# A change to a kernel

A Trainium2 kernel in raw Bass. Each change is traced through the code before it is run; then its result is given, and at the end why.

## The inputs

From the reference program:

~~~python
D_MODEL = 2048
BATCH = 1
SEQ = 256
DEPTH = 1
GRID_W = 64
MIX_WIDTH = D_MODEL
CONV_WIDTH = MIX_WIDTH // 2
NA_HEADS = 16
NA_HEAD_DIM = (MIX_WIDTH - CONV_WIDTH) // NA_HEADS
NA_WIDTH = NA_HEADS * NA_HEAD_DIM
CONV_KERNEL = 31
WIN_ROWS_MAX = 8
WIN_COLS = 16
D_FF = 4 * D_MODEL
IN_COLS = 2 * CONV_WIDTH + 3 * NA_WIDTH
RMS_EPS = 1e-6
LN_EPS = 1e-5
NEG_INF = -1e30
MLA_HEADS = 16
Q_LORA = 512
KV_LORA = 512
QK_NOPE = 128
QK_ROPE = 64
V_HEAD = 128
QK_HEAD = QK_NOPE + QK_ROPE
ROPE_THETA = 10000.0
Q_BLOCK = 128
SGU_WIDTH = D_MODEL
SGU_GROUPS = 8
SGU_GROUP_DIM = SGU_WIDTH // SGU_GROUPS
CHUNK = 128
PEER_HEADS = 8
N_KEYS = 128
N_EXPERTS = N_KEYS * N_KEYS
PEER_TOPK = 16
KEY_DIM = 128
TOKEN_BLOCK = 128
EPS = 1e-6
OFF_CQ = Q_LORA
OFF_CKV = OFF_CQ + KV_LORA
OFF_KPE = OFF_CKV + QK_ROPE
OFF_SGU = OFF_KPE + 2 * SGU_WIDTH
IN_COLS_2 = OFF_SGU + 2 * D_MODEL
_drawn_inputs = setup_inputs
def setup_inputs(seed=0):
    out = dict(first_inputs(seed))
    for name, value in second_inputs(seed + 1).items():
        if name != "x":
            out[name + "_2"] = value
    return out
def setup_inputs(seed=0):
    import zlib
    import numpy as np
    out = dict(_drawn_inputs(seed))
    spreads = {}
    factors = {'b_dw': 3.148,
     'conv_ln_b': 4.581,
     'rpb': 6.706,
     'g_norm1_2': 2.685,
     'g_q_a_2': 8.0,
     'g_kv_a_2': 5.564,
     'sgu_ln_g_2': 5.312,
     'sgu_ln_b_2': 26.381,
     'b_spatial_2': 3.853,
     'b_gate_2': 22.818,
     'g_norm2_2': 8.0}
    for name, (base, spread) in spreads.items():
        noise = np.random.default_rng([zlib.crc32(name.encode()), seed]).standard_normal(out[name].shape)
        drawn = base * np.exp(spread * noise) if base else spread * noise
        out[name] = __import__('jax').numpy.asarray(drawn.astype(out[name].dtype))
    for name, factor in factors.items():
        out[name] = (out[name] * factor).astype(out[name].dtype)
    return out
~~~

## The kernel

This version passes the check below. Parts that the changes do not touch are left out, as marked.

~~~python
from contextlib import ExitStack
import concourse.bass as bass
import numpy as np
from concourse import mybir
F32 = mybir.dt.float32
F32R = mybir.dt.float32r
I32 = mybir.dt.int32
U32 = mybir.dt.uint32
U8 = mybir.dt.uint8
ACT = mybir.ActivationFunctionType
ALU = mybir.AluOpType
AX = mybir.AxisListType
P = 128
T = 256
NH = T // P
D = 2048
# ... lines 17 to 19 left out
TAPS = 31
PADT = T + TAPS - 1
HEADS, HD = 16, 64
GRID_W, WR, WC = 64, 8, 16
ROWS = T // GRID_W
FF = 4 * D
QUARTERS = FF // D
LORA, NOPE, ROPE, VH = 512, 128, 64, 128
QK = NOPE + ROPE
LC = LORA // P
GROUPS, GD = 8, 256
PH, NKEYS, TOPK = 8, 128, 16
PICKS = PH * TOPK
RING = 4
# ... lines 34 to 36 left out
C_ID, C_NA, C_CAUSAL, C_TRIL, C_FREQ, C_IOTA = 0, 128, 384, 512, 640, 672
C_KEPT = 688
C_ALL = 800
# ... lines 40 to 57 left out
    half = ROPE // 2
# ... lines 59 to 69 left out
        for instruction in instructions:
# ... lines 71 to 73 left out
class Core:
# ... lines 75 to 78 left out
        self.outs = 0
        self.ahead = 0
        self.paired = 0
# ... lines 82 to 87 left out
        self.small = sb("small", [P, 64])
        self.ring = sb("ring", [P, RING, 4, 512])
        self.wh = sb("wh", [P, 2, 4, 512], F32R)
        self.wl = sb("wl", [P, 2, 4, 512], F32R)
        self.x = sb("x", [P, NH, D])
        self.th = sb("th", [P, DC, T], F32R)
        self.tl = sb("tl", [P, DC, T], F32R)
        self.ps = ctx.enter_context(nc.psum_tensor("ps", [P, 8, 512], F32))
        self.landed = [sem(f"slab_landed{i}") for i in range(RING)]
        self.high_ready = sem("high_ready")
        self.low_ready = sem("low_ready")
        self.slabs_used = sem("slabs_used")
        self.outs_free = sem("outs_free")
        self.factor = self.small[:, 40:42]
        self.ident = self.const[:, C_ID:C_ID + P]
# ... lines 103 to 111 left out
    def v(self, name, chunk=0, n=1):
        return self.vec[:, VEC_AT[name] + chunk:VEC_AT[name] + chunk + n]
    def new(self, *names):
        self.stage += 1
        sems = [self.nc.alloc_semaphore(f"{n}_{self.stage}") for n in names]
        self.past += sems
        return sems
    def clear_semaphores(self):
        ids = sorted(int(s.num) for s in self.past)
        with self.nc.Block() as block:
            @block.gpsimd
            def _(pool):
                first = 0
                for n in range(1, len(ids) + 1):
                    if n == len(ids) or ids[n] != ids[n - 1] + 1:
                        pool.sem_clear(range(ids[first], ids[n - 1] + 1))
                        first = n
# ... lines 129 to 131 left out
    def load_slab(self, sp, dma, tile, i, first=False):
        if not first:
            sp.wait_ge(self.low_ready, (tile - 1) * (2 * RING) + (2 * i + 2))
        src = dma(i)
        if isinstance(src, tuple):
            for n in range(2):
                sp.dma_start(self.ring[:, i, :, n * T:(n + 1) * T], src[n]).then_inc(self.landed[i], 16)
            return
        sp.dma_start(self.ring[:, i, :, 0:src.shape[-1]], src).then_inc(self.landed[i], 16)
    def split_high(self, act, tile, i, w=512):
        act.wait_ge(self.landed[i], tile * 16 + (self.paired * 16 + 16))
# ... lines 143 to 148 stand in the diff
            self.nc.vector.tensor_tensor(self.wl[:, i % 2, two, 0:w], self.ring[:, i, two, 0:w],
                                         self.wh[:, i % 2, two, 0:w].bitcast(F32), ALU.subtract).then_inc(self.low_ready, 1)
    def multiply_slab(self, pe, tile, i, out, th, tl, chunk, start, stop, w=512, low_chunk=None):
        mm = self.nc.tensor.matmul
        low_chunk = chunk if low_chunk is None else low_chunk
        for k in range(4):
            if k % 2 == 0:
                pe.wait_ge(self.low_ready, tile * (2 * RING) + (2 * i + k // 2 + 1))
            for half in range(NH):
                hi = th[:, chunk + k, half * P:(half + 1) * P]
                lo = tl[:, low_chunk + k, half * P:(half + 1) * P]
                wh, wl = self.wh[:, i % 2, k, 0:w], self.wl[:, i % 2, k, 0:w]
                o = self.ps[:, out + half, 0:w]
                mm(o, hi, wh, start=start and k == 0, stop=False)
# ... lines 163 to 168 stand in the diff
        return rows[i, :, :, bass.ds(col, width)]
    return slab
def over_tiles(eng, n, body):
    body(0, 0)
    pairs = (n - 2) // 2
    if pairs > 1:
        with eng.Fori(0, pairs) as t:
# ... lines 176 to 182 left out
def dense(core, name, n, source, evacuate, nexts, w=512, dve_slab=None, before=None,
          act_tile=None, dve_tile=None, act_slab=None, pool_part=None, after_slab=None, pe_slab=None, block=None, p0=0):
    nc, base, outs = core.nc, core.tiles, core.outs
    split = core.ahead
    core.ahead = 1 if nexts is not None else 0
    next_w = nexts(0).shape[-1] if nexts is not None else 0
# ... lines 189 to 194 left out
        block = block or local.enter_context(nc.Block())
# ... lines 196 to 235 left out
            def read_out(t, parity):
                act.wait_ge(core.slabs_used, (t + base) * RING + (RING + 2))
                for half in range(NH):
                    evacuate(act, t, half, core.ps[:, 2 * (parity ^ p0) + half, 0:w]).then_inc(core.outs_free, 1)
# ... lines 240 to 291 left out
def rms_factor(nc, dve, step, ms, out, tmp, width, eps, mean_ready, rooted, k):
    nc.vector.tensor_scalar(ms, ms, 1.0 / width, eps, ALU.mult, ALU.add).then_inc(mean_ready, 1)
    dve.wait_ge(rooted, k)
    step(nc.vector.reciprocal(out, tmp))
    step(nc.vector.tensor_tensor(tmp, out, out, ALU.mult))
    step(nc.vector.tensor_tensor(tmp, tmp, ms, ALU.mult))
    step(nc.vector.tensor_scalar(tmp, tmp, -0.5, 1.5, ALU.mult, ALU.add))
    step(nc.vector.tensor_tensor(out, out, tmp, ALU.mult))
def newton_root(nc, step, ms, out, tmp):
    step(nc.vector.reciprocal(out, tmp))
    step(nc.vector.tensor_tensor(tmp, out, out, ALU.mult))
# ... lines 303 to 309 stand in the diff
    steps, mean_ready, rooted, x_ready, x_turned, x_high, x_low, x_sums = core.new(
        "dve_steps", "mean_ready", "rooted", "x_ready", "x_turned", "x_high", "x_low", "x_sums")
    parity = 0
    def bank(c):
        return core.ps[:, 4 + c % 4, 0:T]
    def gain(c):
        return core.v(gain_name, c)
    def cols(q):
        return slice(q * 512, (q + 1) * 512)
    if nexts is not None:
        @block.sync
        def _(sp):
            for i in range(RING):
                core.load_slab(sp, nexts, base + 1, i)
    @block.tensor
    def _(pe):
# ... lines 326 to 364 stand in the diff
                if q:
# ... lines 366 to 375 stand in the diff
            squares(q - 1)
# ... lines 377 to 385 stand in the diff
                evacuate(act, half, core.ps[:, 2 * parity + half, :]).then_inc(core.outs_free, 1)
    @block.vector
    def _(dve):
        step = Steps(dve, steps)
# ... lines 390 to 421 stand in the diff
def mlp_stage(core, block, w_up, w_down, gain_row, gains, total, gained, nexts, scratch, junk):
    nc, base, outs = core.nc, core.tiles - 1, core.outs - 1
    parts = core.small[:, 16:24]
    up_rows = w_up.rearrange("(s c p) n -> s p c n", c=4, p=P)
    down_rows = w_down.rearrange("(s c p) n -> s p c n", c=4, p=P)
    NT = D // 512
    done, core.ahead, LAST = RING + core.ahead, 1, QUARTERS - 1
# ... lines 429 to 431 left out
        return lambda i: down_rows[q * 4 + i, :, :, n * 512:(n + 1) * 512]
    with ExitStack() as local:
        core.local = local
# ... lines 435 to 440 stand in the diff
        def _(sp):
            sp.dma_start(gains[:], gain_row.partition_broadcast(P)).then_inc(gains_in, 16)
            def quarter(q, last):
                for n in range(1, NT):
                    for i in range(RING):
                        core.load_slab(sp, up(q, n), q * (2 * NT) + (base + n), i)
                for n in range(NT):
                    for i in range(RING):
                        core.load_slab(sp, down(q, n), q * (2 * NT) + (base + NT + n), i)
                for i in range(RING):
                    core.load_slab(sp, nexts if last else up(q + 1, 0), q * (2 * NT) + (base + 2 * NT), i)
# ... lines 452 to 455 left out
        def _(pe):
            def turn(q, n):
                pe.wait_ge(squared, q * (2 * NT) + 2 * n + 2)
                pe.wait_ge(f_low, q * (2 * NT) + 2 * n + 2)
                for half in range(NH):
                    for j in range(4):
# ... lines 462 to 481 stand in the diff
                tile = q * (2 * NT) + (base + n)
                act.wait_ge(core.slabs_used, tile * RING + (RING + 2))
                for half in range(NH):
                    nc.scalar.activation(relu[:, n % 2, half, :], core.ps[:, 2 * (n % 2) + half, :],
                                         ACT.Relu, scale=core.factor[:, half:half + 1]).then_inc(core.outs_free, 1)
            def high(q, n):
                for half in range(NH):
                    act.wait_ge(turned, q * (2 * NT) + 2 * n + half + 1)
                    nc.scalar.copy(fh[:, 4 * n:4 * n + 4, half * P:(half + 1) * P],
                                   core.ps[:, 4 + half, :].rearrange("p (j t) -> p j t", j=4)).then_inc(f_high, 1)
            def square(n):
                act.wait_ge(core.outs_free, (LAST * (2 * NT) + outs + NT + n) * 2 + 6)
                for half in range(NH):
                    if n:
                        act.wait_ge(summed, 2 * n - 1 + half)
                    nc.scalar.activation(junk[:, half, :], total[:, half, n * 512:(n + 1) * 512], ACT.Square,
                                         accum_out=parts[:, 4 * half + n:4 * half + n + 1]).then_inc(summed, 1)
            def quarter(q, done, last=False):
                for n in range(2 * NT):
                    for i in range(RING):
                        if n * RING + i >= done:
                            core.split_high(act, q * (2 * NT) + (base + n), i)
                        if i == 0 and 1 <= n <= NT:
                            read_out(q, n - 1)
                        if i == 2 and 1 <= n <= NT:
                            high(q, n - 1)
                        if last and i == 2 and n > NT:
                            square(n - 1 - NT)
            quarter(0, done)
            with act.Fori(1, LAST) as q:
                quarter(q, 0)
# ... lines 513 to 519 stand in the diff
            with pool.Fori(0, QUARTERS) as q:
                for n in range(NT):
                    pool.wait_ge(core.outs_free, (q * (2 * NT) + (outs + n)) * 2 + 6)
                    for half in range(NH):
                        r = relu[:, n % 2, half, :]
                        nc.gpsimd.tensor_tensor(square[:, n % 2, half, :], r, r, ALU.mult).then_inc(squared, 1)
        @block.vector
        def _(dve):
            nc.vector.memset(core.small[:, 62:63], 0.0).then_inc(f_low, 2)
            def read_out(q, n):
                tile = q * (2 * NT) + (base + NT + n)
                dve.wait_ge(core.slabs_used, tile * RING + (RING + 2))
                for half in range(NH):
                    o = total[:, half, n * 512:(n + 1) * 512]
                    nc.vector.tensor_tensor(o, core.ps[:, 2 * (n % 2) + half, :], o, ALU.add).then_inc(core.outs_free, 1)
            def low(q, n):
                for half in range(NH):
                    dve.wait_ge(f_high, q * (2 * NT) + 2 * n + half + 1)
                    o = (slice(None), slice(4 * n, 4 * n + 4), slice(half * P, (half + 1) * P))
                    nc.vector.tensor_tensor(fl[o], core.ps[:, 4 + half, :].rearrange("p (j t) -> p j t", j=4),
                                            fh[o].bitcast(F32), ALU.subtract).then_inc(f_low, 1)
            def scale(n):
                dve.wait_ge(core.outs_free, (LAST * (2 * NT) + outs + NT + n) * 2 + 6)
                for half in range(NH):
                    c = slice(n * 512, (n + 1) * 512)
                    nc.vector.tensor_tensor(gained[:, half, c], total[:, half, c], gains[:, c], ALU.mult).then_inc(scaled, 1)
# ... lines 546 to 550 left out
            def others(q, done=0, last=False):
                for n in range(1, 2 * NT):
                    for i in range(RING):
# ... lines 554 to 559 left out
                        if last and i == 1 and n > NT:
                            scale(n - 1 - NT)
            dve.wait_ge(cleared, 1)
            others(0, done)
            first_tile(1, 0)
            with dve.Fori(1, LAST) as q:
                others(q)
                first_tile(q + 1, q)
# ... lines 568 to 578 stand in the diff
    src = bass.AP(rpb.tensor, (WR - 1 + k - row) * (2 * WC - 1) + WC - GRID_W,
                  [[1, GRID_W], [(2 * WR - 1) * (2 * WC - 1), HEADS], [1, GRID_W]])
    dst = bias[r * GRID_W:(r + 1) * GRID_W, :, half, k * GRID_W:(k + 1) * GRID_W]
    sp.dma_start(dst, src).then_inc(biases_in[half], 16)
IN_TILES, MIX_TILES, PAIR_TILES = 10, 14, 8
EVEN_BY_ACT = 10
IN_SLABS, MIX_SLABS = IN_TILES * RING, MIX_TILES * RING
# ... lines 586 to 603 left out
def mixing_stage(core, block, ins, nexts, b):
    nc, base, outs, x = core.nc, core.tiles, core.outs, core.x
    w_in, w_out, rpb, gain_row = (ins[n][0] for n in ("w_in", "w_out", "rpb", "post_mix_g"))
    core.ahead = 1
    const_in, rows_in, taps_in, x_in, rows_turned, rows_copied, taps_turned, taps_copied = core.new(
        "const_in", "rows_in", "taps_in", "x_in", "rows_turned", "rows_copied", "taps_turned", "taps_copied")
    x_turned, x_high, x_low, x_sums, mean_ready, x_rooted, factored = core.new(
        "x_turned", "x_high", "x_low", "x_sums", "mean_ready", "x_rooted", "factor_steps")
    ms, tmp, x_parts = core.small[:, 0:2], core.small[:, 4:6], core.small[:, 24:32]
    scale, side = HD ** -0.5, (TAPS - 1) // 2
# ... lines 614 to 616 left out
    (mean, centred, squared, var, var_in, rooted, normed, sig, affine, silu, c_high, c_low, stat_steps) = core.new(
        "mean", "centred", "squared", "var", "var_in", "rooted", "normed", "sigmoid", "affine", "silu_ready", "conv_high",
        "conv_low", "stat_steps")
    (qk_turned, qk_laid, scored, masked, peaked, exps, inverted, evened, evened_act, probs_turned, probs_laid, mixed, a_high, a_low) = core.new(
# ... lines 621 to 626 stand in the diff
    taps_slabs = -(-len(work) // TAPS_EACH)
    laid_at = [TAPS_FROM + (2 * TAPS * (p + 1) - 1) // TAPS_EACH for p in range(CC // 2)]
    MEAN, VAR, ROOT = b.stat[:, 0, :], b.stat[:, 1, :], b.stat[:, 2, :]
    MIX_BANKS = (5, 4, 6, 7)
    def evacuated(t):
        return core.outs_free, (t + outs) * 2 + 6
    def used(t):
        return core.slabs_used, base * RING + last_mixing_slab(t) + 3
    def bank(t, half):
        return core.ps[:, 2 * (t % 2) + half, :]
# ... lines 637 to 640 left out
    def cols(t):
        return slice((t - IN_TILES) * 512, (t - IN_TILES + 1) * 512)
# ... lines 643 to 680 left out
        step = Steps(pool, windows_made)
# ... lines 682 to 693 left out
    def _(pe):
        mm, turn = nc.tensor.matmul, nc.tensor.transpose
# ... lines 696 to 779 left out
        def sum_squares():
            for c in range(CC):
                pe.wait_ge(squared, c // 4 + 1)
# ... lines 783 to 786 left out
        turn(core.ps[:, 0, 0:VEC_ROWS], b.vec_rows[:], core.ident[0:VEC_ROWS, 0:VEC_ROWS]).then_inc(rows_turned, 1)
        pe.wait_ge(x_in, 16)
        turn_x(0)
        for s in range(MIX_SLABS):
            t, r = mixing_slab(s)
            if r == 0:
                pe.wait_ge(core.outs_free, (t + outs) * 2 + 2)
            if s < RING:
                first_slab(s)
                if s == 1:
                    turn_taps()
                continue
            if s == RING:
# ... lines 800 to 805 stand in the diff
            if 23 <= s < 23 + HEADS:
                turn_probs(s - 23)
            if 21 <= s < 21 + HEADS:
# ... lines 809 to 818 left out
    def _(act):
        def x_high_part(q):
            act.wait_ge(rows_copied, 1)
            for c in range(4 * q, 4 * q + 4):
                act.wait_ge(x_turned, c + 1)
                nc.scalar.activation(core.th[:, c, :], x_bank(c), ACT.Copy, scale=x_gain(c)).then_inc(x_high, 1)
        def x_squares(q):
            for half in range(NH):
# ... lines 827 to 829 left out
                nc.scalar.activation(b.x_squares[:, n % 2, :], x[:, half, q * 512:(q + 1) * 512], ACT.Square,
                                     accum_out=x_parts[:, 4 * half + q:4 * half + q + 1]).then_inc(x_sums, 1)
# ... lines 832 to 839 left out
        def read_out(t):
# ... lines 841 to 843 left out
            for half in range(NH):
                f = core.factor[:, half:half + 1]
                if t < 4:
                    if t >= 2:
                        act.wait_ge(gated_turned, t - 1)
                    nc.scalar.activation(b.raw[:, t % 2, half, T:], bank(t, half)[:, T:], ACT.Sigmoid,
                                         scale=f).then_inc(gates_ready, 1)
# ... lines 851 to 899 left out
        def square(t, half):
            if t > IN_TILES or half == 0:
                act.wait_ge(summed, t - IN_TILES)
            n = 4 * half + t - IN_TILES
            return nc.scalar.activation(b.junk[:, half, :], bank(t, half), ACT.Square, accum_out=parts[:, n:n + 1])
        def sums(t):
            act.wait_ge(*used(t))
            if t > IN_TILES:
                act.wait_ge(core.outs_free, (t + outs) * 2 + 4)
            square(t, 1).then_inc(summed, 1)
            act.wait_ge(scaled, t - IN_TILES + 1)
            square(t, 0).then_inc(core.outs_free, 1)
        for s in range(MIX_SLABS):
# ... lines 913 to 938 left out
            if s == laid_at[-1] + 4:
                act.wait_ge(var_in, 1)
                nc.scalar.activation(ROOT, VAR, ACT.Sqrt).then_inc(rooted, 1)
# ... lines 942 to 950 left out
            if 41 <= s < 44:
                attended_high(s - 40)
            if s in (47, 49, 53):
# ... lines 954 to 960 stand in the diff
        def x_low_part(q):
            for c in range(4 * q, 4 * q + 4):
                dve.wait_ge(x_high, c + 1)
                nc.vector.scalar_tensor_tensor(out=core.tl[:, c, :], in0=x_bank(c), scalar=x_gain(c),
                                               in1=core.th[:, c, :].bitcast(F32), op0=ALU.mult,
                                               op1=ALU.subtract).then_inc(x_low, 1)
# ... lines 967 to 970 left out
        def x_factor():
# ... lines 972 to 974 left out
            nc.vector.tensor_scalar(ms, ms, 1.0 / D, 1e-6, ALU.mult, ALU.add).then_inc(mean_ready, 1)
            dve.wait_ge(x_rooted, 1)
            newton_root(nc, step, ms, core.factor, tmp)
        nc.vector.memset(core.small[:, 8:9], 0.0).then_inc(core.slabs_used, 2)
# ... lines 979 to 1060 left out
        def branch_scale(t):
            if t == IN_TILES:
                dve.wait_ge(gains_in, 16)
            dve.wait_ge(*used(t))
            tt(b.mix[:, 0, cols(t)], bank(t, 0), b.gains[:, cols(t)], ALU.mult).then_inc(scaled, 1)
            dve.wait_ge(summed, t - IN_TILES + 1)
            tt(b.mix[:, 1, cols(t)], bank(t, 1), b.gains[:, cols(t)], ALU.mult).then_inc(core.outs_free, 1)
        for s in range(MIX_SLABS):
# ... lines 1069 to 1100 left out
                attended_low(0)
            if 41 <= s < 44:
                attended_low(s - 40)
# ... lines 1104 to 1113 stand in the diff
    step(tt(t2, x2, sin, ALU.mult))
    step(tt(x1, x1, cos, ALU.mult))
    step(tt(x2, x2, cos, ALU.mult))
    step(tt(x1, x1, t2, ALU.subtract))
    step(tt(x2, x2, t1, ALU.add))
def latent_hooks(core, lat, ch, cl, kr, cos, sin, positions, junk, few):
# ... lines 1120 to 1126 left out
    outs = core.outs
# ... lines 1128 to 1135 left out
    ms, rf, tmp = core.small[:, 0:4], core.small[:, 4:8], core.small[:, 8:12]
    freq = core.const[:, C_FREQ:C_FREQ + 32]
    def bank(c):
        return core.ps[:, 4 + c % 4, 0:T]
# ... lines 1140 to 1163 left out
    def by_vector(dve, slab, step=[]):
        if not step:
            step.append(Steps(dve, done))
        step = step[0]
# ... lines 1168 to 1204 left out
    def by_tensor(pe, slab):
# ... lines 1206 to 1229 left out
ROTATED_FROM, ROTATED_HEADS = 10, 8
ROTATIONS = NH * HEADS // ROTATED_HEADS
def latent_dense(core, block, source, ch, cl, q, kv, nexts, mix, cos, sin, t1_at, t2_at):
    nc, base, outs = core.nc, core.tiles, core.outs
    split, core.ahead = core.ahead, 1
# ... lines 1235 to 1248 left out
        for part in range(2):
# ... lines 1250 to 1256 left out
        def read_out(s):
            act.wait_ge(core.slabs_used, base * RING + s + 3)
            w = width(s)
            o = q[:, :, s * w:(s + 1) * w] if s < 8 else kv[:, :, (s - 8) * w:(s - 7) * w]
            for half in range(NH):
                nc.scalar.copy(o[:, half], core.ps[:, 2 * (s % 2) + half, 0:w]).then_inc(core.outs_free, 1)
# ... lines 1263 to 1271 left out
        step = Steps(dve, rotating)
# ... lines 1273 to 1291 left out
def sgu_hooks(core, u, v, w, g_rows, b_rows, w_in, g_in, b_in, scratch):
    nc = core.nc
    outs = core.outs
    (turned, w_ready, sums, sums_dve, centred, mean_ready, rooted, done, scaled, normed, mixed, read) = core.new(
        "turned", "w_ready", "sums_by_act", "sums_by_dve", "centred", "mean_ready", "rooted", "dve_done",
        "scaled", "normed", "mixed", "read")
    wt, junk = core.scratch(scratch, ("w_spatial_t", [P, GROUPS, P]), ("junk", [P, D]))
    mean, ms, rf, tmp = (core.small[:, k:k + 2] for k in (12, 14, 16, 18))
# ... lines 1300 to 1302 left out
    def by_tensor(pe, slab):
# ... lines 1304 to 1334 left out
        for half in range(NH):
# ... lines 1336 to 1339 left out
    def by_vector(dve, slab, step=[]):
        if not step:
            step.append(Steps(dve, done))
        step = step[0]
# ... lines 1344 to 1380 left out
    nc, base, outs = core.nc, core.tiles, core.outs
    split, core.ahead = core.ahead, 1
    n, tiles = 2 * D // 512, D // 512
    slabs = n * RING
    steps, lead = HEADS + 3, 2
    scale = QK ** -0.5
# ... lines 1387 to 1389 left out
        core.local = local
# ... lines 1391 to 1398 left out
        peak, total, inverse = core.scratch(
            few, ("peaks", [P, 2]), ("totals", [P, HEADS, 2]), ("inverses", [P, HEADS, 2]))
        after = Named()
        after.z_low = z_low
# ... lines 1403 to 1449 left out
        after.read_out_last = lambda dve: read_out_of(dve, n - 1)
        after.merge_last = lambda dve: merge_of(dve, n - 1)
        after.turn, after.high, after.low = turn_merged, high_merged, low_merged
# ... lines 1453 to 1556 left out
        after.open_last = lambda act: open_gates_of(act, n - 1)
# ... lines 1558 to 1598 left out
    half, h, v = u // PH, u % PH, core.nc.vector
# ... lines 1600 to 1627 left out
    step.all(v.scalar_tensor_tensor(out=b.expert_f[:], in0=b.keys_of[:, 0, where], scalar=float(NKEYS),
                                    in1=b.keys_of[:, 1, where], op0=ALU.mult, op1=ALU.add))
# ... lines 1630 to 1643 left out
    nc, base, outs = core.nc, core.tiles, core.outs
    split, core.ahead = core.ahead, 0
    x, W = core.x, 512
    ms, tmp, parts = core.small[:, 0:2], core.small[:, 4:6], core.small[:, 16:24]
    def gain(c):
        return core.v("g_norm2_2", c)
# ... lines 1650 to 1652 left out
        core.local = local
# ... lines 1654 to 1659 left out
        p.landed = core.new(*[f"row_landed{i}" for i in range(GR)])
        p.scores_out = scores_out
        def cols(q):
            return slice(q * W, (q + 1) * W)
        def bank(c):
            return core.ps[:, 4 + c % 4, 0:T]
# ... lines 1666 to 1744 left out
            def high(q):
                for c in range(4 * q, 4 * q + 4):
                    act.wait_ge(x_turned, c + 1)
                    nc.scalar.activation(p.th[:, c, :], bank(c), ACT.Copy, scale=gain(c)).then_inc(x_high, 1)
# ... lines 1749 to 1761 left out
            def read_out(t):
                act.wait_ge(core.slabs_used, (t + 4 + base) * RING + (RING + 2))
                if t >= 2:
                    act.wait_ge(scored, 2 * (t - 1))
                for b in range(2):
                    nc.scalar.copy(p.queries_t[:, t % 2, 2 * b:2 * b + 2, :], core.ps[:, 2 * (t % 2) + b, :].rearrange(
                        "p (c t) -> p c t", c=2)).then_inc(core.outs_free, 1)
# ... lines 1769 to 1813 left out
            def add(q):
                dve.wait_ge(core.slabs_used, (q + base) * RING + (RING + 2))
                nc.vector.tensor_tensor(x[:, :, cols(q)], core.ps[:, 2 * (q % 2):2 * (q % 2) + 2, :], x[:, :, cols(q)],
                                        ALU.add).then_inc(core.outs_free, 2)
            def low(q):
                for c in range(4 * q, 4 * q + 4):
                    dve.wait_ge(x_high, c + 1)
                    nc.vector.scalar_tensor_tensor(out=p.tl[:, c, :], in0=bank(c), scalar=gain(c),
                                                   in1=p.th[:, c, :].bitcast(F32), op0=ALU.mult,
                                                   op1=ALU.subtract).then_inc(x_low, 1)
# ... lines 1824 to 1862 left out
def peer_stage(core, block, p, peer_u, peer_v, counts, gain, out):
    nc = core.nc
    UNITS, KB, SLOTS, HALF = NH * PH, 1024, 6, D // 2
    v_rows = peer_v.rearrange("(a b) d -> a b d", a=NKEYS)
    v_pieces = peer_v.rearrange("e (c n) -> (e c) n", c=2)
    with ExitStack() as local:
        core.local = local
# ... lines 1870 to 1881 left out
        landed, rows = p.landed, p.rows
# ... lines 1883 to 1890 left out
        junk = place("junk", [P, 2, D], at=16 * KB)
# ... lines 1892 to 1896 left out
        summed = place("x_and_pieces", [P, NH, HALF], at=-88 * KB)
# ... lines 1898 to 1900 left out
        gains = place("g_final_rows", [P, D], at=-32 * KB)
# ... lines 1902 to 1905 left out
        ms, rf, tmp, sums_of = core.small[:, 0:2], core.small[:, 2:4], core.small[:, 4:6], core.small[:, 16:24]
# ... lines 1907 to 2071 left out
            def turn(half):
                pe.wait_ge(p.picked, (half + 1) * PH)
                if half:
                    pe.wait_ge(columns, 2)
                for n in range(2):
                    last = nc.tensor.transpose(core.ps[:, 6, n * P:(n + 1) * P], p.keys_of[:, n, half_of(half)], core.ident)
                last.then_inc(turned, 1)
                pe.wait_ge(weighted, half + 1)
                nc.tensor.transpose(core.ps[:, 6, 2 * P:3 * P], weight[:, half_of(half)], core.ident).then_inc(turned, 1)
# ... lines 2081 to 2132 left out
        def _(act):
# ... lines 2134 to 2150 left out
            def read_out(g, bank):
                act.wait_ge(hot_used, g * 8 + (bank * 4 + 12))
                nc.scalar.copy(by_expert[:, :, bass.ds(g * 8 + bank * 4, 4)],
                               core.ps[:, 4 + bank, :].rearrange("p (t k) -> p k t", t=4)).then_inc(read, 1)
# ... lines 2155 to 2228 left out
            for half in range(NH):
                act.wait_ge(piece_used, NH * PICKS - NH + half + 1)
                nc.scalar.activation(result[:, half, HALF:D], summed[:, half, :], ACT.Square,
                                     accum_out=sums_of[:, 4 * half + 2:4 * half + 3]).then_inc(sums, 1)
            for n in range(2 * NH):
# ... lines 2234 to 2236 left out
                nc.scalar.activation(result[:, half, c], left[:, half, c], ACT.Square,
                                     accum_out=sums_of[:, 4 * half + q:4 * half + q + 1]).then_inc(sums, 1)
# ... lines 2239 to 2241 left out
def build(nc, ins, out):
    with ExitStack() as ctx:
        core = Core(nc, ctx)
        KB = 1024
        place = core.place
        w_in, w_out, w_up, w_down = (ins[n][0] for n in ("w_in", "w_out", "w_up", "w_down"))
        w_in2, w_out2 = ins["w_in_2"][0], ins["w_out_2"][0]
# ... lines 2249 to 2259 left out
        m.total = place("totals", [P, HEADS, NH], at=30176)
# ... lines 2261 to 2266 left out
        m.mix = place("mix_gained", [P, NH, D], at=0)
        m.gains = place("post_mix_g_rows", [P, D], at=16384)
        m.junk = junk = place("square_junk", [P, NH, 512], at=80 * KB)
# ... lines 2270 to 2272 left out
        def scale_to(dst, func=ACT.Copy):
            def evacuate(act, t, half, psum):
                return nc.scalar.activation(dst[:, half, bass.ds(t * 512, psum.shape[-1])], psum, func,
                                            scale=core.factor[:, half:half + 1])
# ... lines 2277 to 2291 stand in the diff
        dense(core, "shared_key", 1, None, lambda act, t, half, psum: nc.scalar.activation(
            lat[:, half, KPE:], psum[:, 0:ROPE], ACT.Copy, scale=core.factor[:, half:half + 1]),
              tile_view(w_in2, Z0 + D), w=KPE_W, block=block)
# ... lines 2295 to 2301 left out
        def load_gating(sp):
            sp.dma_start(w_spatial[:], ins["w_spatial_2"][0].rearrange("g t s -> t g s")).then_inc(sgu_in[0], 16)
            sp.dma_start(ln_g[:], ins["sgu_ln_g_2"][0].partition_broadcast(P)).then_inc(sgu_in[1], 16)
            sp.dma_start(ln_b[:], ins["sgu_ln_b_2"][0].partition_broadcast(P)).then_inc(sgu_in[2], 16)
# ... lines 2306 to 2311 left out
        block = ctx.enter_context(nc.Block())
# ... lines 2313 to 2320 left out
        by_scalar, by_vector, by_tensor, mix = sgu_hooks(core, z_u, z_v, w_spatial, ln_g, ln_b, *sgu_in, 52 * KB)
# ... lines 2322 to 2333 left out
        after = gates_and_heads_stage(core, block, gate_source, ins["b_gate_2"][0], q, kv, kr, rotated, causal3[:], z_u,
                                      tile_view(w_out2, 0), 73 * KB, 92 * KB, z_th, z_tl)
        p = Named()
        p.th = place("x_turned_high", [P, DC, T], F32R, at=0)
        p.tl = place("x_turned_low", [P, DC, T], F32R, at=16 * KB)
# ... lines 2339 to 2353 left out
        p.gains = place("g_norm2_rows", [P, D], at=80 * KB)
# ... lines 2355 to 2364 left out
def kernel(**inputs):
# ... lines 2366 to 2370 left out
    arrays, ins = {}, {}
# ... lines 2372 to 2377 left out
        ins[name] = nc.dram_tensor(f"in_{name}", a.shape, _mybir.dt.from_np(a.dtype), kind="ExternalInput").ap()
    arrays["shape_constants"] = shape_constants()
    ins["shape_constants"] = nc.dram_tensor("shape_constants", (P, C_ALL), F32, kind="ExternalInput").ap()
# ... lines 2381 to 2386 left out
~~~

## The check

Each version is built for the chip and then run in the instruction-level simulator with its race detector on. The run must end, and the outputs must be finite and agree with the reference within bounds. A version can fail by a data race, a semaphore race, a deadlock, NaN or inf, wrong values, a read of memory that it has not written, or a refusal by the build. The simulator fills memory that was never written with NaN and refuses most reads of bytes that still belong to an earlier tile.

## Change 1, to the kernel above

~~~diff
--- before.py
+++ after.py
@@ -143,6 +143,12 @@
         act.wait_ge(self.slabs_used, tile * RING + (i + 1))
         for two in (slice(0, 2), slice(2, 4)):
             self.nc.scalar.copy(self.wh[:, i % 2, two, 0:w], self.ring[:, i, two, 0:w]).then_inc(self.high_ready, 1)
+    def split_high_part(self, act, tile, i, part):
+        if part == 0:
+            act.wait_ge(self.landed[i], tile * 16 + (self.paired * 16 + 16))
+            act.wait_ge(self.slabs_used, tile * RING + (i + 1))
+        two = slice(2 * part, 2 * part + 2)
+        self.nc.scalar.copy(self.wh[:, i % 2, two], self.ring[:, i, two]).then_inc(self.high_ready, 1)
     def split_low(self, dve, tile, i, w=512):
         for part, two in enumerate((slice(0, 2), slice(2, 4))):
             dve.wait_ge(self.high_ready, tile * (2 * RING) + (2 * i + part + 1))
@@ -163,6 +169,19 @@
                 mm(o, hi, wl, start=False, stop=False)
                 last = mm(o, lo, wh, start=False, stop=stop and k == 3)
         last.then_inc(self.slabs_used, 1)
+def multiply_last_slab(core, pe, tile, i, out, th, tl, chunk, first_half_done):
+    mm = core.nc.tensor.matmul
+    for half in range(NH):
+        for k in range(4):
+            if half == 0 and k % 2 == 0:
+                pe.wait_ge(core.low_ready, tile * (2 * RING) + (2 * i + k // 2 + 1))
+            hi, lo = (z[:, chunk + k, half * P:(half + 1) * P] for z in (th, tl))
+            wh, wl = core.wh[:, i % 2, k], core.wl[:, i % 2, k]
+            o = core.ps[:, out + half, :]
+            mm(o, hi, wh, start=False, stop=False)
+            mm(o, hi, wl, start=False, stop=False)
+            last = mm(o, lo, wh, start=False, stop=k == 3)
+        last.then_inc(core.slabs_used if half else first_half_done, 1)
 def tile_view(w, col, width=512):
     rows = w.rearrange("(s c p) n -> s p c n", c=4, p=P)
     def slab(i):
@@ -303,7 +322,9 @@
     step(nc.vector.tensor_tensor(tmp, tmp, ms, ALU.mult))
     step(nc.vector.tensor_scalar(tmp, tmp, -0.5, 1.5, ALU.mult, ALU.add))
     step(nc.vector.tensor_tensor(out, out, tmp, ALU.mult))
-def residual_tile_stage(core, block, gained, gained_when, eps, gain_name, junk, nexts=None, evacuate=None, next_w=512):
+class Branch:
+    pass
+def residual_tile_stage(core, block, branch, eps, gain_name, junk, nexts=None, evacuate=None, next_w=512):
     nc, base, outs, x = core.nc, core.tiles, core.outs, core.x
     core.ahead = 1
     ms, rf, tmp, parts, parts_x = (core.small[:, a:b] for a, b in ((0, 2), (2, 4), (4, 6), (16, 24), (24, 32)))
@@ -326,39 +347,53 @@
         def turn(c):
             if c % 4 == 0:
                 pe.wait_ge(x_ready, c // 2 + 2)
-            if c >= 4:
-                pe.wait_ge(x_low, c - 3)
+            pe.wait_ge(x_low, c + 1)
             for half in range(NH):
                 last = nc.tensor.transpose(bank(c)[:, half * P:(half + 1) * P], x[:, half, c * P:(c + 1) * P], core.ident)
             last.then_inc(x_turned, 1)
-        def row_block(i, k):
-            pe.wait_ge(x_low, 4 * i + k + 1)
+        def turn_first(half):
+            pe.wait_ge(x_ready, half + 1)
+            for c in range(4):
+                nc.tensor.transpose(bank(c)[:, half * P:(half + 1) * P], x[:, half, c * P:(c + 1) * P],
+                                    core.ident).then_inc(x_turned, 1)
+        def row_block(i, k, halves=range(NH)):
+            pe.wait_ge(x_low, 4 * i + k + 5 if i else 4 * halves[0] + k + 1)
             if k % 2 == 0:
                 pe.wait_ge(core.low_ready, base * (2 * RING) + (2 * i + k // 2 + 1))
-            for half in range(NH):
+            for half in halves:
                 hi, lo = (z[:, 4 * i + k, half * P:(half + 1) * P] for z in (core.th, core.tl))
                 wh, wl = core.wh[:, i % 2, k], core.wl[:, i % 2, k]
                 o = core.ps[:, 2 * parity + half, :]
                 nc.tensor.matmul(o, hi, wh, start=i == 0 and k == 0, stop=False)
                 nc.tensor.matmul(o, hi, wl, start=False, stop=False)
                 last = nc.tensor.matmul(o, lo, wh, start=False, stop=i == RING - 1 and k == 3)
-            if k == 3:
+            if k == 3 and halves[-1] == NH - 1:
                 last.then_inc(core.slabs_used, 1)
-        for c in range(4):
-            turn(c)
         pe.wait_ge(core.outs_free, outs * 2 + 2)
+        turn_first(0)
+        for k in range(4):
+            row_block(0, k, (0,))
+        turn_first(1)
         for i in range(RING):
             for k in range(4):
                 if k == 3 and i < 3:
                     for c in range(4 * i + 4, 4 * i + 8):
                         turn(c)
-                row_block(i, k)
+                row_block(i, k, range(NH) if i else (1,))
     @block.scalar
     def _(act):
         def high(q):
             for c in range(4 * q, 4 * q + 4):
-                act.wait_ge(x_turned, c + 1)
+                act.wait_ge(x_turned, c + 5)
                 nc.scalar.activation(core.th[:, c, :], bank(c), ACT.Copy, scale=gain(c)).then_inc(x_high, 1)
+        def high_first(half):
+            o = slice(half * P, (half + 1) * P)
+            for c in range(4):
+                act.wait_ge(x_turned, 4 * half + c + 1)
+                nc.scalar.activation(core.th[:, c, o], bank(c)[:, o], ACT.Copy, scale=gain(c)).then_inc(x_high, 1)
+        def root(half):
+            act.wait_ge(mean_ready, half + 1)
+            nc.scalar.activation(tmp[:, half:half + 1], ms[:, half:half + 1], ACT.Sqrt).then_inc(rooted, 1)
         def squares(q):
             act.wait_ge(x_ready, 2 * q + 2)
             for half in range(NH):
@@ -366,10 +401,14 @@
                     act.wait_ge(x_sums, 2 * q - 1 + half)
                 nc.scalar.activation(junk[:, half, :], x[:, half, cols(q)], ACT.Square,
                                      accum_out=parts_x[:, 4 * half + q:4 * half + q + 1]).then_inc(x_sums, 1)
-        act.wait_ge(mean_ready, 1)
-        nc.scalar.activation(tmp, ms, ACT.Sqrt).then_inc(rooted, 1)
-        core.split_high(act, base, 1)
-        high(0)
+        branch.square(act, 0)
+        root(0)
+        branch.square(act, 1)
+        high_first(0)
+        core.split_high_part(act, base, 1, 0)
+        root(1)
+        core.split_high_part(act, base, 1, 1)
+        high_first(1)
         for q in range(1, 4):
             if q > 1:
                 core.split_high(act, base, q)
@@ -377,9 +416,9 @@
             high(q)
         core.split_high(act, base + 1, 0, next_w)
         squares(3)
-        act.wait_ge(mean_ready, 2)
+        act.wait_ge(mean_ready, 3)
         nc.scalar.activation(tmp, ms, ACT.Sqrt).then_inc(rooted, 1)
-        act.wait_ge(steps, 12)
+        act.wait_ge(steps, 18)
         if evacuate is not None:
             act.wait_ge(core.slabs_used, base * RING + (RING + 2))
             for half in range(NH):
@@ -390,32 +429,57 @@
         def mean(sums):
             step(nc.vector.tensor_reduce(ms, sums.rearrange("p (h q) -> p h q", h=NH), AX.X, ALU.add))
             nc.vector.tensor_scalar(ms, ms, 1.0 / D, eps, ALU.mult, ALU.add).then_inc(mean_ready, 1)
-        def add(q):
-            for half in range(NH):
-                nc.vector.scalar_tensor_tensor(out=x[:, half, cols(q)], in0=gained[:, half, cols(q)],
+        def branch_mean(half):
+            dve.wait_ge(branch.squared, half + 1)
+            mine = ms[:, half:half + 1]
+            step(nc.vector.tensor_reduce(mine, parts[:, 4 * half:4 * half + 4], AX.X, ALU.add))
+            nc.vector.tensor_scalar(mine, mine, 1.0 / D, eps, ALU.mult, ALU.add).then_inc(mean_ready, 1)
+        def branch_factor(half):
+            dve.wait_ge(rooted, half + 1)
+            newton_root(nc, step, *(z[:, half:half + 1] for z in (ms, rf, tmp)))
+        def add(q, halves=range(NH)):
+            for half in halves:
+                nc.vector.scalar_tensor_tensor(out=x[:, half, cols(q)], in0=branch.gained[:, half, cols(q)],
                                                scalar=rf[:, half:half + 1], in1=x[:, half, cols(q)],
                                                op0=ALU.mult, op1=ALU.add).then_inc(x_ready, 1)
         def low(q):
             for c in range(4 * q, 4 * q + 4):
-                dve.wait_ge(x_high, c + 1)
+                dve.wait_ge(x_high, c + 5)
                 nc.vector.scalar_tensor_tensor(out=core.tl[:, c, :], in0=bank(c), scalar=gain(c),
                                                in1=core.th[:, c, :].bitcast(F32), op0=ALU.mult,
                                                op1=ALU.subtract).then_inc(x_low, 1)
-        for when in gained_when:
-            dve.wait_ge(*when)
-        mean(parts)
-        dve.wait_ge(rooted, 1)
-        newton_root(nc, step, ms, rf, tmp)
-        add(0)
-        low(0)
+        def low_first(half):
+            o = slice(half * P, (half + 1) * P)
+            for c in range(4):
+                dve.wait_ge(x_high, 4 * half + c + 1)
+                nc.vector.scalar_tensor_tensor(out=core.tl[:, c, o], in0=bank(c)[:, o], scalar=gain(c),
+                                               in1=core.th[:, c, o].bitcast(F32), op0=ALU.mult,
+                                               op1=ALU.subtract).then_inc(x_low, 1)
+        branch.read_first(dve)
+        branch_mean(0)
+        branch_factor(0)
+        dve.wait_ge(*branch.gained_before)
+        add(0, (0,))
+        branch.read_second(dve)
+        if branch.mean_early:
+            branch_mean(1)
+        low_first(0)
+        if not branch.mean_early:
+            branch_mean(1)
+        branch_factor(1)
+        add(0, (1,))
+        low_first(1)
+        branch.gain_last(dve)
         for q in range(1, 4):
+            if q == 3:
+                dve.wait_ge(*branch.gained_last)
             add(q)
             core.split_low(dve, base, q)
             low(q)
         core.split_low(dve, base + 1, 0, next_w)
         dve.wait_ge(x_sums, 2 * 4)
         mean(parts_x)
-        dve.wait_ge(rooted, 2)
+        dve.wait_ge(rooted, 3)
         newton_root(nc, step, ms, core.factor, tmp)
     core.tiles += 1
     core.outs += 1
@@ -435,6 +499,7 @@
         cleared, squared, turned, f_high, f_low, gains_in, added, summed, scaled = core.new(
             "cleared", "squared", "turned", "f_high", "f_low", "gain_rows_in", "quarters_added", "squares_summed",
             "branch_scaled")
+        first_half_done, last_read, last_squared = core.new("first_half_done", "last_tile_read", "last_tile_squared")
         fh, fl, relu, square = core.scratch(scratch, ("fh", [P, DC, T], F32R), ("fl", [P, DC, T], F32R),
                                             ("relu", [P, 2, NH, 512]), ("square", [P, 2, NH, 512]))
         @block.sync
@@ -462,20 +527,24 @@
                         last = nc.tensor.transpose(core.ps[:, 4 + half, j * P:(j + 1) * P],
                                                    square[:, n % 2, half, j * P:(j + 1) * P], core.ident)
                     last.then_inc(turned, 1)
-            def quarter(q, first):
+            def quarter(q, first, last=False):
                 for n in range(first, 2 * NT):
                     tile = q * (2 * NT) + (base + n)
                     pe.wait_ge(core.outs_free, (q * (2 * NT) + (outs + n)) * 2 + 2)
                     for i in range(RING):
                         if n == NT:
                             pe.wait_ge(f_low, q * (2 * NT) + 2 * i + 4)
+                        if last and n == 2 * NT - 1 and i == RING - 1:
+                            multiply_last_slab(core, pe, tile, i, 2 * (n % 2), fh, fl, 4 * i, first_half_done)
+                            continue
                         core.multiply_slab(pe, tile, i, 2 * (n % 2), *((core.th, core.tl) if n < NT else (fh, fl)),
                                            4 * i, i == 0, i == RING - 1)
                         if i == 1 and 1 <= n <= NT:
                             turn(q, n - 1)
             quarter(0, 1)
-            with pe.Fori(1, QUARTERS) as q:
+            with pe.Fori(1, LAST) as q:
                 quarter(q, 0)
+            quarter(LAST, 0, True)
         @block.scalar
         def _(act):
             def read_out(q, n):
@@ -513,7 +582,6 @@
             quarter(LAST, 0, True)
             core.split_high(act, base + QUARTERS * 2 * NT, 0)
             nc.scalar.activation(core.small[:, 60:61], core.ident[:, 0:1], ACT.Sqrt)
-            square(NT - 1)
         @block.gpsimd
         def _(pool):
             nc.gpsimd.memset(total[:], 0.0).then_inc(cleared, 1)
@@ -568,11 +636,34 @@
             dve.wait_ge(gains_in, 16)
             others(LAST, last=True)
             core.split_low(dve, base + QUARTERS * 2 * NT, 0)
-            read_out(LAST, NT - 1)
-            scale(NT - 1)
+    last_tile, last_outs = base + QUARTERS * 2 * NT - 1, outs + QUARTERS * 2 * NT - 1
+    end = slice((NT - 1) * 512, NT * 512)
+    def last_square(act, half):
+        act.wait_ge(last_read, half + 1)
+        act.wait_ge(summed, 2 * NT - 2)
+        nc.scalar.activation(junk[:, half, :], total[:, half, end], ACT.Square,
+                             accum_out=parts[:, 4 * half + NT - 1:4 * half + NT]).then_inc(last_squared, 1)
+    def read_half(half):
+        o = total[:, half, end]
+        return nc.vector.tensor_tensor(o, core.ps[:, 2 * ((NT - 1) % 2) + half, :], o, ALU.add)
+    def read_first(dve):
+        dve.wait_ge(first_half_done, 1)
+        read_half(0).then_inc(last_read, 1)
+    def read_second(dve):
+        dve.wait_ge(core.slabs_used, last_tile * RING + (RING + 2))
+        read_half(1).then_inc(last_read, 1)
+    def gain_last(dve):
+        dve.wait_ge(last_read, 2)
+        nc.vector.memset(core.small[:, 62:63], 0.0).then_inc(core.outs_free, 2)
+        for half in range(NH):
+            nc.vector.tensor_tensor(gained[:, half, end], total[:, half, end], gains[:, end], ALU.mult).then_inc(scaled, 1)
+    branch = Branch()
+    branch.square, branch.read_first, branch.read_second, branch.gain_last = last_square, read_first, read_second, gain_last
+    branch.squared, branch.gained, branch.mean_early = last_squared, gained, False
+    branch.gained_before, branch.gained_last = (scaled, 2 * NT - 2), (scaled, 2 * NT)
     core.tiles += QUARTERS * 2 * NT - 1
     core.outs += QUARTERS * 2 * NT - 1
-    return (summed, 2 * NT), (scaled, 2 * NT)
+    return branch
 def load_biases(sp, rpb, bias, biases_in, n):
     row, k = n // ROWS, n % ROWS
     half, r = row // (P // GRID_W), row % (P // GRID_W)
@@ -621,6 +712,7 @@
         "qk_turned", "qk_laid", "scored", "masked", "peaks_ready", "exps_ready", "inverted", "probs_even", "probs_even_by_act", "probs_turned",
         "probs_laid", "mixed", "attended_high", "attended_low")
     gains_in, summed, scaled = core.new("gain_rows_in", "squares_summed", "branch_scaled")
+    first_half_done, last_squared, last_scaled = core.new("first_half_done", "last_tile_squared", "last_tile_scaled")
     biases_in = (upper_biases_in, lower_biases_in)
     parts = core.small[:, 16:24]
     work = [(c, k) for c0 in range(0, CC, 2) for k in range(TAPS) for c in (c0, c0 + 1)]
@@ -800,6 +892,9 @@
                 pe.wait_ge(taps_copied, 1)
             if t >= IN_TILES:
                 pe.wait_ge(*((c_low, r + 1) if r < 2 else (a_low, 2 * (r - 1))))
+            if s == MIX_SLABS - 1:
+                multiply_last_slab(core, pe, base + s // RING, s % RING, 2 * (t % 2), core.th, core.tl, 4 * r, first_half_done)
+                continue
             core.multiply_slab(pe, base + s // RING, s % RING, 2 * (t % 2), core.th, core.tl, 4 * r, r == 0, r == RING - 1)
             if s in (5, 9, 13, 17):
                 turn_gated(s // RING - 1)
@@ -954,7 +1049,6 @@
                 sums({47: 10, 49: 11, 53: 12}[s])
         core.split_high(act, base + MIX_TILES, 0)
         nc.scalar.activation(core.small[:, 60:61], core.ident[:, 0:1], ACT.Sqrt)
-        sums(MIX_TILES - 1)
     @block.vector
     def _(dve):
         tt = nc.vector.tensor_tensor
@@ -1104,10 +1198,34 @@
             if s in (47, 49, 53):
                 branch_scale({47: 10, 49: 11, 53: 12}[s])
         core.split_low(dve, base + MIX_TILES, 0)
-        branch_scale(MIX_TILES - 1)
+    LAST_TILE = MIX_TILES - 1
+    def last_square(act, half):
+        if half == 0:
+            act.wait_ge(first_half_done, 1)
+            act.wait_ge(*evacuated(LAST_TILE - 1))
+        else:
+            act.wait_ge(*used(LAST_TILE))
+        n = 4 * half + LAST_TILE - IN_TILES
+        nc.scalar.activation(b.junk[:, half, :], bank(LAST_TILE, half), ACT.Square,
+                             accum_out=parts[:, n:n + 1]).then_inc(last_squared, 1)
+    def gain_half(half):
+        return nc.vector.tensor_tensor(b.mix[:, half, cols(LAST_TILE)], bank(LAST_TILE, half), b.gains[:, cols(LAST_TILE)],
+                                       ALU.mult)
+    def read_first(dve):
+        dve.wait_ge(first_half_done, 1)
+        dve.wait_ge(*evacuated(LAST_TILE - 1))
+        gain_half(0).then_inc(last_scaled, 1)
+    def gain_last(dve):
+        dve.wait_ge(last_scaled, 1)
+        gain_half(1).then_inc(core.outs_free, 2)
+    branch = Branch()
+    branch.square, branch.read_first, branch.read_second, branch.gain_last = last_square, read_first, lambda dve: None, gain_last
+    branch.squared, branch.gained, branch.mean_early = last_squared, b.mix, True
+    branch.gained_before = evacuated(LAST_TILE - 1)
     core.tiles += MIX_TILES
     core.outs += MIX_TILES
-    return evacuated(MIX_TILES - 1)
+    branch.gained_last = core.outs_free, core.outs * 2 + 4
+    return branch
 def rotate(nc, step, x1, x2, cos, sin, t1, t2):
     tt = nc.vector.tensor_tensor
     step(tt(t1, x1, sin, ALU.mult))
@@ -2277,15 +2395,15 @@
             return evacuate
         block_1 = ExitStack()
         block = block_1.enter_context(nc.Block())
-        when = mixing_stage(core, block, ins, tile_view(w_up, 0), m)
-        residual_tile_stage(core, block, m.mix, (when,), 1e-6, "pre_mlp_g", junk)
+        branch = mixing_stage(core, block, ins, tile_view(w_up, 0), m)
+        residual_tile_stage(core, block, branch, 1e-6, "pre_mlp_g", junk)
         total = place("mlp", [P, NH, D], at=48 * KB)
         mlp = place("mlp_gained", [P, NH, D], at=32 * KB)
         mlp_gain = place("post_mlp_g_rows", [P, D], at=64 * KB)
-        when = mlp_stage(core, block, w_up, w_down, ins["post_mlp_g"][0], mlp_gain, total, mlp, tile_view(w_in2, 0), 0, junk)
+        branch = mlp_stage(core, block, w_up, w_down, ins["post_mlp_g"][0], mlp_gain, total, mlp, tile_view(w_in2, 0), 0, junk)
         KPE, Z0 = 2 * LORA, 2 * LORA + ROPE
         lat = place("latents", [P, NH, 2 * LORA + ROPE], at=64 * KB)
-        residual_tile_stage(core, block, mlp, when, 1e-6, "g_norm1_2", junk, tile_view(w_in2, LORA),
+        residual_tile_stage(core, block, branch, 1e-6, "g_norm1_2", junk, tile_view(w_in2, LORA),
                             lambda act, half, psum: scale_to(lat)(act, 0, half, psum))
         dense(core, "latents", 1, None, lambda act, t, half, psum: scale_to(lat)(act, 1, half, psum),
               tile_view(w_in2, 2 * LORA, KPE_W), block=block, p0=1)
~~~

### Trace

1. The hunks in order.
 - `split_high_part`: splits one `wh` pair, with one `high_ready` increment.
 - `multiply_last_slab`: half-major matmuls, incrementing `first_half_done` and then `slabs_used`.
 - Residual PE: half-wise first transposes into banks 4-7, `row_block` by halves, and shifted `x_turned`/`x_low` counts.
 - Residual ACT: `branch.square`, `root(half)`, `high_first`, and waits of 3 and 18.
 - Residual DVE: `branch_mean`, `branch_factor`, `low_first`, and gains brought in through `branch`.
 - MLP: new semaphores, last quarter peeled off, last read, square and scale moved into closures.
 - Mixing: the same for tile 13 (banks 2 and 3), with `last_squared` and `last_scaled`.
 - `build`: passes `branch`.

2. Do the shifted counts agree? The first chunks give `x_turned` 4+4 increments, then one per chunk, so chunk c >= 4 reaches c+5. `high` and `low` wait `c + 5`. `turn(4)` waits `x_low` 5, which is chunk 0 of half 1. `turn(8)` waits 9, which is chunk 4. `turn(15)` waits 16, which is chunk 11. Each is the last reader of the same bank. `row_block(0,k,(0,))` waits k+1, `(1,)` waits k+5, and i=3,k=3 waits 20, the total of 8+12. The counts agree.

3. Can `turn_first(1)` write bank 4 columns 128:256 while ACT or DVE reads columns 0:128 of it? Before it, PE runs `row_block(0, 3, (0,))`, which waits `x_low` 4. Each `low_first(0)` read waited on its `x_high`, so both readers of all four banks are finished. That closes the bank conflict. Within `turn_first` each transpose has its own increment, so ACT on bank c meets PE on bank c+1 only.

4. Slab accounting. In the first pass `halves[-1] == NH - 1` is false, so `slabs_used` moves once for slab 0, in the half 1 pass. Each of banks 0 and 1 gets its own `start` at k=0. `outs_free >= outs * 2 + 2` names the tile two earlier, evacuated before either closure starts. This wait needs nothing from the residual stage.

5. Statistics. `steps`: three means of one step and three Newton runs of five give 18, as waited. The `rooted` values are 1, 2, 3 and the `mean_ready` values 1, 2, 3. `root(1)` touches only column 1 of `tmp`, so `branch_factor(0)` on column 0 is not disturbed.

6. Is there a cycle in the MLP case? DVE: `read_first`, mean 0, factor 0, add half 0, `read_second`, `low_first(0)`, mean 1. ACT: square 0, root 0, square 1 (needs `last_read` 2, from `read_second`), `high_first(0)`, slab part 0, root 1. `low_first(0)` needs `high_first(0)`, whose needs are already issued. `branch_mean(1)` needs square 1, also earlier. No cycle. In the mixing case `branch_mean(1)` comes before `low_first(0)`; it needs square 1, which stands behind root 0 (needs mean 0, earlier on DVE) and itself waits only for PE's last slab, and PE waits for nothing of the residual stage there. No cycle either.

7. Slab parts. `split_high_part(act, base, 1, 0)` waits `slabs_used` base*4+2. With the initial 2 this means the last slab of the previous stage, the previous user of `wh[:, 1]`. `split_low` for slab 1 waits `high_ready` 2*1+1 and +2, matched by the two parts.

8. MLP last tile. `last_square` waits `last_read` half+1 and `summed` 6. `square(0..2)` run at n=5, 6, 7 and give exactly 6, so `parts` and `junk` are ordered. It reads `total` in SBUF. PSUM bank 2 is read by DVE alone after `first_half_done`, while PE writes bank 3. `gained_before` is `scaled` 6, from scales 0..2. The last columns wait `scaled` 8, after `gain_last`. The `outs_free` increment of 2 follows `last_read` 2. All ordered.

9. Mixing last tile, half 1. `last_square(act, 1)` waits `used(13)` and reads bank 3. DVE reads bank 3 in `gain_half(1)`, in `gain_last`, after `branch_mean(1)` waited `last_squared` 2. So ACT is finished first. `gained_last` is new outs*2+4, equal to old (13+outs)*2+6, after the increment of 2.

10. Mixing last tile, half 0. ACT: `act.wait_ge(first_half_done, 1)`, `act.wait_ge(*evacuated(LAST_TILE - 1))`, then a Square reading `bank(LAST_TILE, 0)`, bank 2. DVE in `read_first`: `dve.wait_ge(first_half_done, 1)`, `dve.wait_ge(*evacuated(LAST_TILE - 1))`, then `gain_half(0)`, also reading `bank(LAST_TILE, half)`, bank 2. Is one ordered behind the other? `last_squared` is waited only in `branch_mean(0)`, after the gain was issued. `last_scaled` is waited only by DVE in `gain_last`. ACT never waits on it. Both queues are released by the same two events, and both stream 512 columns over all 128 partitions of one bank.

11. Is a read beside a read harmless? The Trainium skill's PSUM page says that two different engines on one bank and quadrant at once collide, ScalarE read with VectorE read included, with wrong data returned. The removed code kept them apart: `sums` squared half 1 first, waited `scaled`, then squared half 0, while `branch_scale` took half 0, waited `summed`, then half 1. For tile 13 both waits went with `sums(MIX_TILES - 1)` and `branch_scale(MIX_TILES - 1)`, and half 0 received no replacement.

12. Can other work separate them in time? After `split_high(base+14, 0)` ACT has the small Sqrt, and DVE has `split_low`. Both precede the end of PE's first half or leave both engines waiting on it. Nothing printed forces separation, so the overlap is the expected schedule.

13. Forecast: counts, cycles, accumulation and arithmetic hold. The fault is the unordered ACT and DVE access to PSUM bank 2 for tile 13, half 0, met in the first block before the MLP runs. A race detector that treats bank conflicts as races should stop there. The remaining doubt is whether it reports two reads.

Verdict before the run: it fails with a data race (chance of passing: 13 in 100).

### Result

The version failed with a data race.

~~~text
PsumBankConflict: PSUM bank conflict (core 0): DVE READ(ps) and the earlier Activation READ(ps) both use PSUM bank 2, partitions 0-31, and nothing orders them: the earlier instruction is Activation instruction #283 and engine DVE is only synchronized with Activation instructions through #281.
Prior Instruction I-3885 : ACT Activation wait:S[outs_free]>=30 out=[dt.float32@square_junk_76_set:[[1024, 128], [1, 512]], dt.float32@small_51_set+19:[[64, 128], [1, 1]]] in=[dt.float32@ps_set+1024:[[4096, 128], [1, 512]], 0, 1, 0] func=ActivationFunctionType.Square  update:S[last_tile_squared_7]++1
Current Instruction I-3973 : DVE TensorTensor wait:S[outs_free]>=30 out=[dt.float32@mix_gained_74_set+1536:[[4096, 128], [1, 512]]] in=[dt.float32@ps_set+1024:[[4096, 128], [1, 512]], dt.float32@post_mix_g_rows_75_set+1536:[[2048, 128], [1, 512]]] op=AluOpType.mult  update:S[last_tile_scaled_7]++1
~~~

## Trying a fix

Step 10 found it: Activation #283, the Square I-3885, and DVE's I-3973 both read bank 2, both waiting `outs_free` >= 30; DVE knows Activation only through #281. A repair must order them; waiting `last_squared` 1 in `read_first` keeps the square first, ahead of `branch_mean(0)`.

~~~diff
--- before.py
+++ after.py
@@ -1215,4 +1215,5 @@
         dve.wait_ge(first_half_done, 1)
         dve.wait_ge(*evacuated(LAST_TILE - 1))
+        dve.wait_ge(last_squared, 1)
         gain_half(0).then_inc(last_scaled, 1)
     def gain_last(dve):
~~~

DVE reaches bank 2 only after the half 0 Square has completed. That Square needs PE's first half and tile 12's evacuation, nothing from `read_first`, so no cycle arises. Bank 3 already has its order through `last_squared` 2, and the MLP squares read SBUF. No count changes. The remaining risk is a second fault behind the first, in the residual halves or the MLP closures, which the failed run never reached. Chance of passing: 85 in 100.

The patched version passed the check.

The pass confirms that the added `dve.wait_ge(last_squared, 1)` orders the two bank 2 reads, and the check found no second fault behind them; the patched version was not run on a chip. It cures the fault and gives up only the overlap of the half 0 square with its gain. The gain could also be issued after `branch_mean(0)`, whose wait on `branch.squared` already follows the square.

## Why change 1 failed

The deciding rule is in the message: a ScalarE and a VectorE read of one PSUM bank and quadrant conflict when nothing orders them; the Trainium skill's PSUM page says that such reads at once raise a collision and mostly return wrong data. Before the change the waits on `scaled` and `summed` in `sums` and `branch_scale` kept the engines on different halves. The values on a chip would be at risk whenever the reads overlap; that was not run.

The trace in hindsight. Steps 10 and 11 decided it, and hold but for step 10's "only in `branch_mean(0)`": `branch_mean(1)` waits on `last_squared` too, also after the gain. Step 3's "PE on bank c+1 only" is too narrow: once bank c is turned, PE may be on any later bank or past them all, but not on bank c. The step 13 doubt is settled: the detector does report two reads. Step 12's "the overlap is the expected schedule" is a guess; the message shows only that nothing orders the pair. Its claim that `split_high` and `split_low` come before the end of PE's first half is unsupported too: `split_high` waits on a slab's DMA and on `slabs_used`, `split_low` waits on `split_high`, and nothing printed orders them ahead of `first_half_done`. The failing run does not confirm steps 2 to 9, since it stopped at this pair; the patched version keeps the lines they trace, adds one wait in `read_first`, and passes.

To carry over. When PSUM accesses are moved out of code where two engines took turns through semaphores, check that a wait, or a chain of waits, still orders them wherever both engines touch one bank and quadrant, two reads included. Shared release conditions order neither against the other.
